# A change to a kernel

A Trainium2 kernel in Tile for eight cores. Each change is traced through the code before it is run; then its result is given, and at the end why.

## The inputs

From the reference program:

~~~python
D_MODEL = 1024
BATCH = 1
SEQ = 2048
DEPTH = 1
HEAD_DIM = 64
W_A = D_MODEL // 4
W_B = D_MODEL // 2
W_C = D_MODEL // 4
NH_A = W_A // HEAD_DIM
NH_B = W_B // HEAD_DIM
NG_C = 4
G_C = W_C // NG_C
N_HEADS_TOTAL = NH_A + NH_B + W_C // HEAD_DIM
MIX_WIDTH = W_A + W_B + W_C
IN_COLS = 2 * W_A + 3 * W_B + W_C
CHUNK = 128
SB_BLOCK = 128
POOL_WINDOWS = (2, 4, 8, 16)
D_FF = ((8 * D_MODEL // 3) + 127) // 128 * 128
CONV_WIDTH = 3
EPS = 1e-6
kernel_name = "hybrid_sgu_stickbreak_pool_convffn"
_drawn_inputs = setup_float32
def setup_float32(seed: int = 0) -> dict:
    key = jax.random.key(0)
    ks = jax.random.split(key, 16)
    f32 = jnp.float32
    def nrm(k, shape, scale):
        return jax.random.normal(k, shape, f32) * scale
    return {
        "x": nrm(ks[0], (BATCH, SEQ, D_MODEL), 1.0),
        "norm1_g": 1.0 + nrm(ks[1], (DEPTH, D_MODEL), 0.05),
        "w_in": nrm(ks[2], (DEPTH, D_MODEL, IN_COLS), D_MODEL ** -0.5),
        "sgu_norm_g": 1.0 + nrm(ks[3], (DEPTH, W_A), 0.05),
        "sgu_w": nrm(ks[4], (DEPTH, NH_A, CHUNK, CHUNK), 0.05),
        "sgu_b": 1.0 + nrm(ks[5], (DEPTH, NH_A, CHUNK), 0.05),
        "pool_w": nrm(ks[6], (DEPTH, NG_C, G_C, G_C), G_C ** -0.5),
        "pool_scale": 1.0 + nrm(ks[7], (DEPTH, W_C), 0.05),
        "mix_norm_g": 1.0 + nrm(ks[8], (DEPTH, MIX_WIDTH), 0.05),
        "w_o": nrm(ks[9], (DEPTH, MIX_WIDTH, D_MODEL), MIX_WIDTH ** -0.5),
        "norm2_g": 1.0 + nrm(ks[10], (DEPTH, D_MODEL), 0.05),
        "w_up": nrm(ks[11], (DEPTH, D_MODEL, 2 * D_FF), D_MODEL ** -0.5),
        "conv_w": nrm(ks[12], (DEPTH, CONV_WIDTH, 2 * D_FF), CONV_WIDTH ** -0.5),
        "conv_b": nrm(ks[13], (DEPTH, 2 * D_FF), 0.01),
        "w_down": nrm(ks[14], (DEPTH, D_FF, D_MODEL), D_FF ** -0.5),
        "final_g": 1.0 + nrm(ks[15], (D_MODEL,), 0.05),
    }
def setup_float32(seed=0):
    import zlib
    import numpy as np
    out = dict(_drawn_inputs(seed))
    spreads = {}
    factors = {'sgu_norm_g': 8.0, 'sgu_b': 7.794, 'pool_scale': 3.039, 'conv_b': 8.0}
    for name, (base, spread) in spreads.items():
        noise = np.random.default_rng([zlib.crc32(name.encode()), seed]).standard_normal(out[name].shape)
        drawn = base * np.exp(spread * noise) if base else spread * noise
        out[name] = __import__('jax').numpy.asarray(drawn.astype(out[name].dtype))
    for name, factor in factors.items():
        out[name] = (out[name] * factor).astype(out[name].dtype)
    return out
def setup_inputs():
    return {k: jnp.asarray(v).astype(jnp.bfloat16) for k, v in setup_float32(0).items()}
~~~

## The kernel

This version passes the check below.

~~~python
from concourse import mybir, bass
F32 = mybir.dt.float32
BF16 = mybir.dt.bfloat16
AF = mybir.ActivationFunctionType
ALU = mybir.AluOpType
AX = mybir.AxisListType
P = 128
GROUPS = [list(range(8))]
EPS = 1e-6
NF = 22
def input_shard_spec():
    return {}
def _after(tc, later, earlier, why):
    tc.add_manual_dep(
        later.ins,
        earlier.ins.name,
        mybir.DependencyInfo(mybir.DependencyClass.NoSync, mybir.DependencyReason.DATA),
        reason=why,
    )
def kernel(tc, ins, outs):
    nc = tc.nc
    mm = nc.tensor.matmul
    out = outs[0]
    x = ins["x"]
    pid_sp = nc.sync.partition_id()
    from contextlib import ExitStack
    with ExitStack() as es:
        const = es.enter_context(tc.sbuf_pool(name="const", bufs=1))
        wts = es.enter_context(tc.sbuf_pool(name="wts", bufs=1))
        act = es.enter_context(tc.sbuf_pool(name="act", bufs=1))
        small = es.enter_context(tc.sbuf_pool(name="small", bufs=1))
        work = es.enter_context(tc.sbuf_pool(name="work", bufs=2))
        pmm = es.enter_context(tc.psum_pool(name="pmm", bufs=2))
        attn_psum = ExitStack()
        psz = attn_psum.enter_context(tc.psum_pool(name="psz", bufs=2))
        pav = attn_psum.enter_context(tc.psum_pool(name="pav", bufs=2))
        reg = es.enter_context(tc.sbuf_pool(name="reg", bufs=1))
        es.enter_context(tc.manual_schedule(engines={mybir.EngineType.PE}))
        class Region:
            def __init__(self, at, end):
                self.at, self.end = at, end
            def tile(self, shape, dtype, name):
                n = 4 if dtype == F32 else 2
                for d in shape[1:]:
                    n *= d
                t = reg.tile(shape, dtype, name=name, offset=self.at)
                self.at += -(-n // 32) * 32
                assert self.at <= self.end, name
                return t
        SP_BYTES, ALL_BYTES, WO_BYTES = 34816, 34816 + 40960, 34816 + 40960 + 16384
        REG_BYTES = WO_BYTES + 16384
        win = Region(SP_BYTES, ALL_BYTES)
        early = Region(9216, SP_BYTES)
        def _sync(later, earlier):
            tc.add_manual_dep(
                later.ins,
                earlier.ins.name,
                mybir.DependencyInfo(mybir.DependencyClass.Sync, mybir.DependencyReason.DATA),
                reason="bulk loads keep out of the way of the exchanges",
            )
        front = ExitStack()
        front.enter_context(tc.manual_schedule(engines={mybir.EngineType.DVE, mybir.EngineType.Activation}))
        xb = [act.tile([P, 1024], BF16, name=f"x{b}") for b in range(2)]
        w_in = ins["w_in"]
        stage = Region(ALL_BYTES, WO_BYTES).tile([P, 8, 1024], BF16, name="stage")
        w_qk = win.tile([P, 8, 8, 128], BF16, name="w_qk")
        w_v = win.tile([P, 8, 512], BF16, name="w_v")
        w_a = win.tile([P, 8, 512], BF16, name="w_a")
        win.at = SP_BYTES + 34816
        w_p = win.tile([P, 8, 256], BF16, name="w_p")
        wi = w_in[0].rearrange("(k p) c -> p k c", p=P)
        send = [early.tile([P, 8, 192], BF16, name=f"send{b}") for b in range(2)]
        early.at = SP_BYTES - 5632
        hT_all = act.tile([P, 2, 8, P], BF16, name="hT", tag="hT")
        hT = [hT_all[:, b, :, :] for b in range(2)]
        rowsg = early.tile([P, P], BF16, name="rowsg")
        rows1 = early.tile([P, P], BF16, name="rows1")
        rows2 = early.tile([P, P], BF16, name="rows2")
        sguw = early.tile([P, 4, P], BF16, name="sguw")
        xh = early.tile([P, 1024], BF16, name="xh")
        hTh = act.tile([P, 8, P], BF16, name="hTh", tag="yT1")
        heat = Region(0, 9216).tile([P, 512], BF16, name="heat")
        nc.vector.memset(heat[:], 1.0)
        warm = pav.tile([P, 512], F32, name="warm", tag="av")
        def heating(n):
            for _ in range(n):
                mm(warm[:], heat[:, 0:128], heat[:], start=True, stop=True)
        heating(12)
        nc.vector.memset(rowsg[:], 0.0)
        nc.vector.memset(rows1[:], 0.0)
        nc.vector.memset(rows2[:], 0.0)
        pid_v = nc.vector.partition_id()
        nc.scalar.dma_start(out=rowsg[0:8, :], in_=ins["norm1_g"][0].rearrange("(k p) -> k p", p=P))
        def load_x(b):
            nc.sync.dma_start(out=xb[b][:], in_=x[0, bass.ds(pid_sp * 128 + 1024 * b, 128), :])
        load_x(0)
        for c in range(4):
            nc.sync.dma_start(out=stage[:, 2 * c:2 * c + 2, :], in_=wi[:, 2 * c:2 * c + 2, 512:1536])
            if c == 2:
                load_x(1)
        nc.gpsimd.memset(xh[:], 0.0)
        for c in range(2):
            nc.sync.dma_start(out=w_v[:, 4 * c:4 * c + 4, :], in_=wi[:, 4 * c:4 * c + 4, 1536:2048])
        for c in range(2):
            nc.sync.dma_start(out=w_a[:, 4 * c:4 * c + 4, :], in_=wi[:, 4 * c:4 * c + 4, 0:512])
        nc.sync.dma_start(out=xh[0:16, :], in_=x[0, bass.ds(((pid_sp + 15) & 15) * 128 + 112, 16), :])
        nc.sync.dma_start(out=xh[16:32, :], in_=x[0, bass.ds(pid_sp * 128 + 1008, 16), :])
        second = []
        def dma2(**kw):
            second.append(nc.sync.dma_start(**kw))
        cw = ins["conv_w"]
        dma2(out=rows1[8:16, :], in_=ins["norm2_g"][0].rearrange("(k p) -> k p", p=P))
        dma2(out=rows1[16:24, :], in_=ins["mix_norm_g"][0].rearrange("(k p) -> k p", p=P))
        dma2(out=rows1[24:28, :], in_=ins["sgu_b"][0])
        dma2(out=sguw[:], in_=ins["sgu_w"][0].rearrange("h t s -> t h s"))
        sgug = const.tile([P, 256], BF16, name="sgug")
        dma2(out=sgug[:], in_=ins["sgu_norm_g"][0].partition_broadcast(P))
        dma2(out=w_p[:], in_=wi[:, :, 2048:2304])
        pscale = const.tile([P, 256], BF16, name="pscale")
        dma2(out=pscale[:], in_=ins["pool_scale"][0].partition_broadcast(P))
        poolw = const.tile([P, 2, 64], BF16, name="poolw")
        for g in range(4):
            dma2(out=poolw[64 * (g % 2):64 * (g % 2) + 64, g // 2, :], in_=ins["pool_w"][0, g])
        dma2(out=rows1[28:72, :], in_=ins["conv_b"][0].rearrange("(k p) -> k p", p=P))
        dma2(out=rows1[72:116, :], in_=cw[0, 0].rearrange("(k p) -> k p", p=P))
        dma2(out=rows2[0:44, :], in_=cw[0, 1].rearrange("(k p) -> k p", p=P))
        dma2(out=rows2[44:88, :], in_=cw[0, 2].rearrange("(k p) -> k p", p=P))
        fing = const.tile([P, 1024], BF16, name="fing")
        dma2(out=fing[:], in_=ins["final_g"][:].partition_broadcast(P))
        wup_d = ins["w_up"][0].rearrange("(k p) c -> p k c", p=P)
        NG = 6
        w_up = []
        late = Region(SP_BYTES, ALL_BYTES)
        g2reg = Region(WO_BYTES, REG_BYTES)
        bulk = []
        def bulk_dma(out_, in_):
            d = nc.sync.dma_start(out=out_, in_=in_)
            if len(bulk) >= 2:
                _sync(d, bulk[-2])
            for g in gate:
                _sync(d, g)
            bulk.append(d)
        gate = []
        def hold(inst):
            gate[:] = [inst]
        def load_up(g):
            n = min(4, NF - 4 * g) * P
            pair = []
            for h in range(2):
                t = (wts if g < 2 else g2reg if g == 2 else late).tile([P, 8, n], BF16, name=f"wup{g}_{h}")
                for k in range(0, 8, 4):
                    bulk_dma(t[:, k:k + 4, :], wup_d[:, k:k + 4, 2816 * h + 512 * g:2816 * h + 512 * g + n])
                pair.append(t)
            w_up.append(pair)
        def select01(t, pattern, base, cm, op=ALU.is_ge, inv=0.0, src=1.0):
            nc.gpsimd.memset(t, src)
            nc.gpsimd.affine_select(out=t, in_=t, pattern=pattern, compare_op=op, fill=inv, base=base, channel_multiplier=cm)
        ident = const.tile([P, P], BF16, name="ident")
        select01(ident[:], [[1, P]], 0, -1, op=ALU.is_equal)
        shift = const.tile([P, P], BF16, name="shift")
        select01(shift[:], [[1, P]], -64, -1, op=ALU.is_equal)
        tri = const.tile([P, P], BF16, name="tri")
        select01(tri[:], [[-1, P]], 0, 1, src=-8.0)
        never = const.tile([P, P], BF16, name="never")
        select01(never[:], [[1, P]], 0, -1, op=ALU.is_gt, inv=-1e30, src=0.0)
        nhalf = const.tile([P, 8], F32, name="nhalf")
        nc.gpsimd.memset(nhalf[:], -0.5)
        idx8 = small.tile([P, 8], F32, name="idx8")
        nc.gpsimd.iota(idx8[:], pattern=[[1, 8]], base=0, channel_multiplier=0, allow_small_or_imprecise_dtypes=True)
        gv = const.tile([P, 8], F32, name="gv")
        tp = pmm.tile([P, P], BF16, name="tpv", tag="mm")
        nc.tensor.transpose(tp[:], rowsg[:], ident[:])
        nc.vector.tensor_copy(gv[:], tp[:, 0:8])
        g1 = gv[:]
        def rms_scale(src, name):
            scr = work.tile([P, 1024], BF16, name="scr", tag="scr", bufs=1)
            ss = small.tile([P, 1], F32, name=f"ss_{name}")
            nc.scalar.activation(scr[:], src, AF.Square, scale=1.0 / 32, accum_out=ss[:])
            ms = small.tile([P, 1], F32, name=f"ms_{name}")
            nc.vector.tensor_scalar(ms[:], ss[:], EPS, None, ALU.add)
            rs = small.tile([P, 1], F32, name=f"rs_{name}")
            nc.gpsimd.tensor_tensor(rs[:], ms[:], nhalf[:, 0:1], ALU.pow)
            return rs
        def transpose_scale(src, dst, g, n=P, parts=(0, 1)):
            for c in parts:
                tp = pmm.tile([P, 4, P], BF16, name="tp", tag="mm")
                for k in range(4):
                    nc.tensor.transpose(tp[:, k, :], src[:, 512 * c + P * k:512 * c + P * k + P], ident[:])
                last = nc.vector.tensor_tensor(dst[:, 4 * c:4 * c + 4, :], tp[:, :, 0:n], g[:, 4 * c:4 * c + 4].unsqueeze(2).to_broadcast([P, 4, n]), ALU.mult)
            return last
        nc.gpsimd.memset(hTh[:], 0.0)
        def scaled(src, name):
            rs = rms_scale(src[:], name)
            xn = work.tile([P, 1024], BF16, name="xn")
            nc.vector.tensor_scalar(xn[:], src[:], rs[:], None, ALU.mult)
            return xn
        recv_all = act.tile([P, 16, 192], BF16, name="recv_all", tag="recv_gT")
        recv = [recv_all[:, 8 * b:8 * b + 8, :] for b in range(2)]
        def arrange(copy, c, q):
            copy(w_qk[:, 2 * c:2 * c + 2, :, 64 * q:64 * q + 64], stage[:, 2 * c:2 * c + 2, 512 * q:512 * q + 512].rearrange("p k (h d) -> p k h d", d=64))
        def qk_part(b, k):
            if k == 0:
                qk_ps[b] = [pav.tile([P, 4, P], F32, name="psqk", tag="av") for _ in range(2)]
            for h in range(8):
                mm(qk_ps[b][h // 4][:, h % 4, :], w_qk[:, k, h, :], hT[b][:, k, :], start=(k == 0 and h % 4 == 0), stop=(k == 7), skip_group_check=True)
        def qk_out(b):
            nc.vector.tensor_copy(send[b][:, 0:4, 0:128], qk_ps[b][0][:])
            nc.scalar.copy(send[b][:, 4:8, 0:128], qk_ps[b][1][:])
        def v_part(b):
            v_mm(b, range(8))
            send_qkv(b)
        def v_mm(b, ks):
            if ks[0] == 0:
                v_ps[b] = pmm.tile([P, 512], F32, name="pv", tag="mm")
            for k in ks:
                mm(v_ps[b][:], hT[b][:, k, :], w_v[:, k, :], start=(k == 0), stop=(k == 7))
        def send_qkv(b):
            pv = v_ps[b]
            sent = nc.vector.tensor_copy(send[b][:, :, 128:192], pv[:].rearrange("p (h d) -> p h d", d=64))
            if b == 0:
                for d in second:
                    _sync(d, sent)
            with tc.collective(replica_groups=GROUPS, shared_outs=[recv[b]], sems=1, stream=f"qkv{b}") as cc:
                inc = cc.remote_dma_broadcast_einops(recv[b], send[b][:], remote_sem=cc.sems[0], rearrange="R P S F -> S P R F")
                cc.wait_inc(cc.sems[0], inc, acquire=[recv[b]])
        qk_ps, v_ps = [None, None], [None, None]
        xn0 = scaled(xb[0], "x0")
        heating(2)
        arrange(nc.scalar.copy, 0, 1)
        arrange(nc.vector.tensor_copy, 0, 0)
        normed = transpose_scale(xn0, hT[0], g1)
        arrange(nc.scalar.copy, 1, 1)
        arrange(nc.vector.tensor_copy, 1, 0)
        heating(4)
        for k in range(4):
            qk_part(0, k)
        arrange(nc.scalar.copy, 2, 1)
        arrange(nc.vector.tensor_copy, 2, 0)
        for k in range(4, 6):
            qk_part(0, k)
        xn1 = scaled(xb[1], "x1")
        arrange(nc.vector.tensor_copy, 3, 0)
        arrange(nc.vector.tensor_copy, 3, 1)
        transpose_scale(xn1, hT[1], g1)
        for k in range(6, 8):
            qk_part(0, k)
        qk_out(0)
        breg = Region(WO_BYTES, REG_BYTES)
        ph = breg.tile([P, 256], BF16, name="ph")
        def halo_square():
            scr = work.tile([P, 1024], BF16, name="scr", tag="scr", bufs=1)
            halo_ss = small.tile([P, 1], F32, name="ss_xh")
            nc.scalar.activation(scr[:], xh[:], AF.Square, scale=1.0 / 32, accum_out=halo_ss[:])
            halo_rs.append(halo_ss)
        def halo_rate():
            ms = small.tile([P, 1], F32, name="ms_xh")
            nc.vector.tensor_scalar(ms[:], halo_rs[0][:], EPS, None, ALU.add)
            halo_rs[0] = small.tile([P, 1], F32, name="rs_xh")
            nc.gpsimd.tensor_tensor(halo_rs[0][:], ms[:], nhalf[:, 0:1], ALU.pow)
        def halo_scale():
            xn = work.tile([P, 1024], BF16, name="xn")
            nc.vector.tensor_scalar(xn[:], xh[:], halo_rs[0][:], hmask[:], ALU.mult, ALU.mult)
            halo_rs.append(xn)
        def halo_t(c):
            transpose_scale(halo_rs[1], hTh[:, :, 0:32], g1, 32, (c,))
        halo_rs = []
        def halo_pool():
            php = pmm.tile([P, 256], F32, name="php", tag="mm")
            for k in range(8):
                mm(php[:], hTh[:, k, :], w_p[:, k, :], start=(k == 0), stop=(k == 7))
            nc.vector.tensor_copy(ph[:], php[:])
        gelus = []
        btiles = [
            {
                n: breg.tile(shape, dt, name=f"{n}{b}")
                for n, shape, dt in (
                    ("uv", [P, 512], F32), ("sqv", [P, 4, 64], F32), ("vg", [P, 256], BF16),
                    ("yac", [P, 8, 64], F32), ("pb", [P, 256], BF16), ("dT", [P, 2, P], BF16), ("yn", [P, 512], BF16),
                )
            }
            for b in range(2)
        ]
        rates = {}
        def head_rate(src, name):
            sq = work.tile([P, 8, 64], F32, name="sq", tag="scr", bufs=1)
            nc.scalar.activation(sq[:], src, AF.Square, scale=0.125)
            ss = small.tile([P, 8], F32, name=f"hs_{name}")
            nc.vector.tensor_reduce(ss[:], sq[:], AX.X, ALU.add)
            nc.vector.tensor_scalar(ss[:], ss[:], EPS, None, ALU.add)
            rates[name] = small.tile([P, 8], F32, name=f"hr_{name}")
            nc.gpsimd.tensor_tensor(rates[name][:], ss[:], nhalf[:], ALU.pow)
        def head_scale(src, dst, name):
            nc.vector.tensor_tensor(dst, src, rates[name][:].unsqueeze(2).to_broadcast([P, 8, 64]), ALU.mult)
        pas = [None, None]
        def gate_in(b, part):
            if part == 0:
                pas[b] = pav.tile([P, 512], F32, name="pa", tag="av")
            for k in range(2 * part, 2 * part + 2):
                mm(pas[b][:], hT[b][:, k, :], w_a[:, k, :], start=(k == 0), stop=(k == 7))
            if part == 3:
                nc.vector.tensor_copy(btiles[b]["uv"][:], pas[b][:])
        def gelu(b):
            uv = btiles[b]["uv"]
            gelus.append(nc.scalar.activation(uv[:], uv[:], AF.Gelu))
        def pool_in(b):
            pp = pmm.tile([P, 256], F32, name="pp", tag="mm")
            for k in range(8):
                mm(pp[:], hT[b][:, k, :], w_p[:, k, :], start=(k == 0), stop=(k == 7))
            nc.vector.tensor_copy(btiles[b]["pb"][:], pp[:])
        sgu_rs = []
        def sgu_square(b):
            uv, sq = btiles[b]["uv"], btiles[b]["sqv"]
            v4 = uv[:, 256:512].rearrange("p (h d) -> p h d", d=64)
            nc.vector.tensor_tensor(sq[:], v4, v4, ALU.mult)
            ss = small.tile([P, 4], F32, name=f"sgs{b}")
            nc.vector.tensor_reduce(ss[:], sq[:], AX.X, ALU.add)
            nc.vector.tensor_scalar(ss[:], ss[:], 1.0 / 64, EPS, ALU.mult, ALU.add)
            rs = small.tile([P, 4], F32, name=f"sgr{b}")
            nc.gpsimd.tensor_tensor(rs[:], ss[:], nhalf[:, 0:4], ALU.pow)
            sgu_rs.append(rs)
        def sgu_scale(b):
            uv, sq, vg = btiles[b]["uv"], btiles[b]["sqv"], btiles[b]["vg"]
            v4 = uv[:, 256:512].rearrange("p (h d) -> p h d", d=64)
            nc.vector.tensor_tensor(sq[:], v4, sgu_rs[b][:].unsqueeze(2).to_broadcast([P, 4, 64]), ALU.mult)
            nc.vector.tensor_tensor(vg[:], sq[:].rearrange("p h d -> p (h d)"), sgug[:], ALU.mult)
        def sgu_mix(b):
            bt = btiles[b]
            uv, vg, yac = bt["uv"], bt["vg"], bt["yac"]
            pss = pmm.tile([P, 4, 64], F32, name="pss", tag="mm")
            for h in range(4):
                mm(pss[:, h, :], wmT[:, h, :], vg[:, 64 * h:64 * h + 64], start=(h == 0), stop=True, skip_group_check=True)
            nc.vector.tensor_tensor(yac[:, 0:4, :], pss[:], sgub.unsqueeze(2).to_broadcast([P, 4, 64]), ALU.add)
            nc.vector.tensor_tensor(yac[:, 0:4, :], yac[:, 0:4, :], uv[:, 0:256].rearrange("p (h d) -> p h d", d=64), ALU.mult)
        def gate_rate(b):
            head_rate(btiles[b]["yac"][:], f"ac{b}")
        def gate_scale(b):
            head_scale(btiles[b]["yac"][:], btiles[b]["yn"][:].rearrange("p (h d) -> p h d", d=64), f"ac{b}")
        def sgu_out(b):
            yn = btiles[b]["yn"]
            tp = pmm.tile([P, 4, P], BF16, name="tpy", tag="mm")
            for k in range(4):
                nc.tensor.transpose(tp[:, k, :], yn[:, P * k:P * k + P], ident[:])
            for a in range(2):
                gsl = gm[:, 6 * a:6 * a + 2].unsqueeze(2).to_broadcast([P, 2, P])
                nc.vector.tensor_tensor(yT[b][:, 6 * a:6 * a + 2, :], tp[:, 2 * a:2 * a + 2, :], gsl, ALU.mult)
        def pool_mix(b):
            bt = btiles[b]
            pb, dT = bt["pb"], bt["dT"]
            for q in range(2):
                pd = pmm.tile([P, 2, P], F32, name="pd", tag="mm")
                mm(pd[:], pb[:, P * q:P * q + P], band[b][:, 2 * q:2 * q + 2, :], start=True, stop=False)
                mm(pd[:, :, 0:16], ph[:, P * q:P * q + P], hband[b][:, 2 * q:2 * q + 2, :], start=False, stop=True)
                nc.vector.tensor_copy(dT[0:64, q, :], pd[0:64, 0, :])
                nc.vector.tensor_copy(dT[64:128, q, :], pd[64:128, 1, :])
        def pool_out(b):
            dT, yac = btiles[b]["dT"], btiles[b]["yac"]
            pc = pmm.tile([P, 2, P], F32, name="pc", tag="mm")
            for q in range(2):
                mm(pc[:, q, :], dT[:, q, :], pw[:, q, :], start=(q == 0), stop=True, skip_group_check=True)
            nc.vector.tensor_copy(yac[:, 4:8, :], pc[:].rearrange("p q (h d) -> p (q h) d", d=64))
        spp = [Region(0, 9216), Region(9216, SP_BYTES)]
        q2 = [None, None]
        sp = {}
        barrier = []
        yb_recv = [act.tile([P, 8, 64], BF16, name=f"ybr{b}") for b in range(2)]
        def phase(insts_prev, inst):
            for p_ in insts_prev:
                _after(tc, inst, p_, "activation table order")
        shifted = []
        areg = Region(SP_BYTES, ALL_BYTES)
        acc = {}
        def attn_prep(b):
            t = act.tile([P, 1024], BF16, name=f"q2_{b}", tag=f"qx{b}")
            for c in range(2):
                ps = psz.tile([P, 512], F32, name="psq", tag="z") if b == 0 else pmm.tile([P, 512], F32, name="psq", tag="mm")
                shifted.append(mm(ps[:], shift[:], recv[b][:, 4 * c:4 * c + 4, 0:128], start=True, stop=True))
                copy = nc.vector.tensor_copy if c == 0 else nc.scalar.copy
                copy(t[:, 512 * c:512 * c + 512], ps[:])
            for i in range(8 * b + 7, 8 * b - 1, -1):
                lo = 128 * i - 1024 * b
                a = areg.tile([P, 1024 - lo], BF16, name=f"acc{i}")
                nc.sync.dma_start(out=a[64:128, :], in_=t[64:128, lo:1024])
                nc.gpsimd.memset(a[0:64, 0:128], 0.0)
                acc[b, i] = a[:]
            if b == 1:
                a = areg.tile([P, 8, 1024], BF16, name="accs")
                nc.sync.dma_start(out=a[64:128, :, :], in_=t[64:128, :].unsqueeze(1).to_broadcast([64, 8, 1024]))
                for i in range(8):
                    acc[b, i] = a[:, i, :]
            q2[b] = t
        def kmat(i):
            return recv[i // 8][:, i % 8, 0:128]
        def chunks(lo):
            return [(max(lo, 512 * c), 512 * c + 512) for c in range(2) if 512 * c + 512 > lo]
        def attn_soft(b, i):
            lo = max(0, 128 * i - 1024 * b)
            ps = psz.tile([P, 1024], F32, name="z1", tag="z")
            for a, e in chunks(lo):
                mm(ps[:, a:e], kmat(i), q2[b][:, a:e], start=True, stop=True, skip_group_check=True)
            if i >= 8 * b:
                mm(ps[:, lo:lo + 128], ident[:], never[:], start=False, stop=True, skip_group_check=True)
            t = spp[b].tile([P, 1024 - lo], BF16, name=f"sp{b}_{i}")
            last = nc.scalar.activation(t[:], ps[:, lo:1024], AF.Softplus, scale=0.125)
            sp[b, i] = t
            if i > 0:
                sums.append((b, i, t, 1024 - lo))
            phase(barrier, last)
            softs.append(last)
        def add_sums(b, i, t, w):
            fold = work.tile([64, 1024], BF16, name="fold", bufs=2)
            nxt = acc[b, i - 1][0:64, -w:]
            nc.gpsimd.tensor_copy(fold[:, 0:w], t[64:128, :])
            if i == 8 * b + 7:
                nc.vector.tensor_tensor(nxt, fold[:, 0:w], t[0:64, :], ALU.add)
            else:
                nc.vector.tensor_tensor(fold[:, 0:w], fold[:, 0:w], t[0:64, :], ALU.add)
                nc.vector.tensor_tensor(nxt, acc[b, i][0:64, :], fold[:, 0:w], ALU.add)
        softs, exps = [], []
        def scores(b, i):
            lo = max(0, 128 * i - 1024 * b)
            s = sp[b, i]
            ps = psz.tile([P, 1024], F32, name="z2", tag="z")
            for a, e in chunks(lo):
                mm(ps[:, a:e], kmat(i), acc[b, i][:, a - lo:e - lo], start=True, stop=False, skip_group_check=True)
            if i >= 8 * b:
                mm(ps[:, lo:lo + 128], ident[:], never[:], start=False, stop=False, skip_group_check=True)
            for a, e in chunks(lo):
                mm(ps[:, a:e], tri[:], s[:, a - lo:e - lo], start=False, stop=True, skip_group_check=True)
            att = work.tile([P, 1024], BF16, name="att", bufs=3)
            ex = nc.scalar.activation(att[:, lo:1024], ps[:, lo:1024], AF.Exp, scale=0.125)
            phase(barrier, ex)
            exps.append(ex)
            return att
        av = [None, None]
        def values(b, i, att):
            if i == 8 * b + 7:
                av[b] = pav.tile([P, 8, 64], F32, name="av", tag="av")
            lo = max(0, 128 * i - 1024 * b)
            for j in range(7, lo // 128 - 1, -1):
                mm(av[b][:, j, :], att[:, 128 * j:128 * j + 128], recv[i // 8][:, i % 8, 128:192], start=(i == 8 * b + 7 and j == 7), stop=(i == 0), skip_group_check=True)
        def send_y(b):
            ysend = work.tile([P, 8, 64], BF16, name="ybs", tag="th")
            head_scale(av[b][:], ysend[:], f"b{b}")
            with tc.collective(replica_groups=GROUPS, shared_outs=[yb_recv[b]], sems=1, stream=f"y{b}") as cc:
                inc = cc.remote_dma_broadcast_einops(yb_recv[b], ysend[:], remote_sem=cc.sems[0], rearrange="R P S F -> S P R F")
                cc.wait_inc(cc.sems[0], inc, acquire=[yb_recv[b]])
        x2 = [None, None]
        halo = [act.tile([P, 9, 16], BF16, name=f"halo{b}") for b in range(2)]
        nc.gpsimd.memset(halo[0][:, 0, :], 0.0)
        def mix_t(b):
            tp = pmm.tile([P, 4, P], BF16, name="tpb", tag="mm")
            yb = yb_recv[b].rearrange("p h d -> p (h d)")
            for k in range(4):
                arrived = nc.tensor.transpose(tp[:, k, :], yb[:, P * k:P * k + P], ident[:])
            nc.vector.tensor_tensor(yT[b][:, 2:6, :], tp[:], gm[:, 2:6].unsqueeze(2).to_broadcast([P, 4, P]), ALU.mult)
            x2[b] = act.tile([P, 1024], F32, name=f"x2_{b}", tag=f"qx{b}")
            hold(arrived)
        def mix_o(b, c):
            po = pmm.tile([P, 512], F32, name="po", tag="mm")
            order = (2, 3, 4, 5, 0, 1, 6, 7) if b == 0 else (0, 1, 6, 7, 2, 3, 4, 5)
            for n, k in enumerate(order):
                mm(po[:], yT[b][:, k, :], w_o[:, k, 512 * c:512 * c + 512], start=(n == 0), stop=(n == 7))
            nc.vector.tensor_tensor(x2[b][:, 512 * c:512 * c + 512], po[:], xb[b][:, 512 * c:512 * c + 512], ALU.add)
        mixed = [None, None]
        def mix_rate(b):
            rates[f"m{b}"] = rms_scale(x2[b][:], f"m{b}")
        def mix_scale(b):
            mixed[b] = work.tile([P, 1024], BF16, name="xn")
            nc.vector.tensor_scalar(mixed[b][:], x2[b][:], rates[f"m{b}"][:], None, ALU.mult)
        def mix_norm(b):
            transpose_scale(mixed[b], h2T[b][:, :, 2:130], g2)
            hs = small.tile([P, 8, 2], BF16, name=f"hs{b}")
            nc.vector.tensor_copy(hs[:], h2T[b][:, :, 128:130])
            if b == 1:
                nc.vector.tensor_copy(halo[1][:, 0, :], halo[0][:, 8, :])
            dst = halo[b][:, 1:9, :]
            with tc.collective(replica_groups=GROUPS, shared_outs=[dst], sems=1, stream=f"halo{b}") as cc:
                inc = cc.remote_dma_broadcast_einops(dst, hs[:].rearrange("p k c -> p (k c)"), remote_sem=cc.sems[0], repeat="R p f -> S p R f")
                cc.wait_inc(cc.sems[0], inc, acquire=[dst])
        def halo_in(b):
            nc.vector.tensor_copy(h2T[b][:, :, 0:2], halo[b][:, bass.ds(pid_v, 1), :].rearrange("p o (k c) -> p (o k) c", c=2))
        gT = [None]
        ffn_last = [None]
        silus = []
        pending, taps = [], []
        def last_tap():
            while taps:
                dst, src, w, t1 = taps.pop(0)
                nc.vector.scalar_tensor_tensor(dst, src, w, t1, ALU.mult, ALU.add)
        def finish():
            while pending:
                j0, hs, nh, zc = pending.pop(0)
                th = work.tile([P, 2, 2, P], BF16, name="th", tag="th")
                phase(exps, nc.scalar.activation(th[:, :, 0:nh], zc[0][:, :, 0:nh], AF.Silu))
                nc.vector.tensor_tensor(gT[0][:, j0:j0 + 2, hs], th[:, :, 0:nh], zc[1][:, :, 0:nh], ALU.mult)
        def ffn(u, halves):
            if gT[0] is None:
                gT[0] = act.tile([P, NF, 2, P], BF16, name="gT", tag="recv_gT")
            hs = slice(halves[0], halves[-1] + 1)
            nh = len(halves)
            g, j0 = u // 2, 2 * u
            zc = [work.tile([P, 2, 2, P], BF16, name=f"zc{h}") for h in range(2)]
            for j in (j0, j0 + 1):
                jj = j - 4 * g
                for h in range(2):
                    pu = pff.tile([P, 2, 130], F32, name="pu", tag="pu")
                    for k in range(8):
                        ffn_last[0] = mm(pu[:, 0:nh, :], w_up[g][h][:, k, P * jj:P * jj + P], h2T_all[:, hs, k, :], start=(k == 0), stop=(k == 7), skip_group_check=True)
                    w0, w1, w2, bb = conv_scalars(h, j)
                    t1 = work.tile([P, 2, P], F32, name="t1", bufs=3)[:, 0:nh]
                    nc.scalar.activation(t1, pu[:, 0:nh, 2:130], AF.Identity, scale=w2, bias=bb)
                    nc.vector.scalar_tensor_tensor(t1, pu[:, 0:nh, 1:129], w1, t1, ALU.mult, ALU.add)
                    last_tap()
                    taps.append((zc[h][:, j - j0, 0:nh], pu[:, 0:nh, 0:128], w0, t1))
                if j == j0:
                    finish()
            pending.append((j0, hs, nh, zc))
        ereg = Region(SP_BYTES, ALL_BYTES)
        def down(b):
            every = ereg.tile([P, 8, 1024], BF16, name=f"every{b}")
            x3 = x2[b]
            for c in range(2):
                pd = pmm.tile([P, 512], F32, name="pdn", tag="mm")
                for j in range(NF):
                    mm(pd[:], gT[0][:, j, b, :], w_dn[min(j // 7, 2)][:, j - 7 * min(j // 7, 2), 512 * c:512 * c + 512], start=(j == 0), stop=(j == NF - 1))
                nc.vector.tensor_tensor(x3[:, 512 * c:512 * c + 512], pd[:], x2[b][:, 512 * c:512 * c + 512], ALU.add)
            rs = rms_scale(x3[:], f"f{b}")
            o = work.tile([P, 1024], BF16, name="o", tag="scr", bufs=1)
            nc.vector.scalar_tensor_tensor(o[:], x3[:], rs[:], fing[:], ALU.mult, ALU.mult)
            with tc.collective(replica_groups=GROUPS, shared_outs=[every[:]], sems=1, stream=f"out{b}") as cc:
                inc = cc.remote_dma_broadcast_einops(every[:], o[:], remote_sem=cc.sems[0], repeat="R p f -> S p R f")
                cc.wait_inc(cc.sems[0], inc, acquire=[every[:]])
            nc.sync.dma_start(out=out[0, 1024 * b:1024 * b + 1024, :].rearrange("(r p) f -> p r f", p=P), in_=every[:])
        pos = const.tile([P, 4, 16], F32, name="pos")
        setup = nc.gpsimd.iota(pos[:], pattern=[[0, 4], [1, 16]], base=1, channel_multiplier=0, allow_small_or_imprecise_dtypes=True)
        _after(tc, setup, normed, "activations first")
        pidf = const.tile([P, 1], F32, name="pidf")
        pid128 = small.tile([P, 1], F32, name="pid128")
        hmask = const.tile([P, 1], F32, name="hmask")
        hm = small.tile([P, 1], F32, name="hm")
        _after(tc, nc.gpsimd.memset(hm[:], 1.0), normed, "activations first")
        nc.gpsimd.affine_select(out=hm[:], in_=hm[:], pattern=[[0, 1]], compare_op=ALU.is_ge, fill=0.0, base=-16, channel_multiplier=1)
        band = [win.tile([P, 4, P], BF16, name=f"band{b}") for b in range(2)]
        hband = [breg.tile([P, 4, 16], BF16, name=f"hband{b}") for b in range(2)]
        b01 = early.tile([P, 4, P], BF16, name="b01")
        h01 = [early.tile([P, 4, 16], BF16, name=f"h01_{b}") for b in range(2)]
        invc = early.tile([P, 4, 16], F32, name="invc")
        tmpb = early.tile([P, 4, 16], F32, name="tmpb")
        WINDOWS = (2, 4, 8, 16)
        _after(tc, nc.gpsimd.memset(b01[:], 1.0), normed, "activations first")
        nc.gpsimd.affine_select(out=b01[:], in_=b01[:], pattern=[[0, 4], [1, P]], compare_op=ALU.is_ge, fill=0.0, base=0, channel_multiplier=-1)
        for b in range(2):
            select01(h01[b][:], [[0, 4], [0, 16]], 15 + 16 * b, -1)
        for g, w in enumerate(WINDOWS):
            nc.gpsimd.affine_select(out=b01[:, g, :], in_=b01[:, g, :], pattern=[[-1, P]], compare_op=ALU.is_ge, fill=0.0, base=w - 1, channel_multiplier=1)
            for b in range(2):
                nc.gpsimd.affine_select(out=h01[b][:, g, :], in_=h01[b][:, g, :], pattern=[[-1, 16]], compare_op=ALU.is_ge, fill=0.0, base=w - 17 - 16 * b, channel_multiplier=1)
        def bands():
            nc.vector.tensor_copy(pidf[:], idx8[:, bass.ds(pid_v, 1)])
            nc.vector.tensor_scalar(pid128[:], pidf[:], 128.0, None, ALU.mult)
            nc.vector.tensor_tensor(hmask[:], hm[:], pidf[:], ALU.max)
            nc.vector.tensor_scalar(hmask[:], hmask[:], 1.0, None, ALU.min)
            for g, w in enumerate(WINDOWS):
                nc.vector.tensor_scalar(invc[:, g, :], pos[:, g, :], pid128[:], float(w), ALU.add, ALU.min)
            nc.vector.reciprocal(invc[:], invc[:])
            nc.vector.tensor_tensor(tmpb[:], b01[:, :, 0:16], invc[:], ALU.mult)
            for g, w in enumerate(WINDOWS):
                nc.vector.scalar_tensor_tensor(band[1][:, g, :], b01[:, g, :], 1.0 / w, ident[:], ALU.mult, ALU.subtract)
                nc.vector.tensor_scalar(hband[1][:, g, :], h01[1][:, g, :], 1.0 / w, None, ALU.mult)
        def bands_first():
            nc.vector.tensor_copy(band[0][:], band[1][:])
            nc.vector.tensor_tensor(band[0][:, :, 0:16], tmpb[:], ident[:, 0:16].unsqueeze(1).to_broadcast([P, 4, 16]), ALU.subtract)
            nc.vector.tensor_tensor(hband[0][:], h01[0][:], invc[:], ALU.mult)
        pw = const.tile([P, 2, P], BF16, name="pw")
        nc.gpsimd.memset(pw[:], 0.0)
        def pool_weights():
            for g in range(4):
                a, q = 64 * (g % 2), g // 2
                nc.vector.tensor_tensor(pw[a:a + 64, q, a:a + 64], poolw[a:a + 64, q, :], pscale[a:a + 64, 64 * g:64 * g + 64], ALU.mult)
        v_part(0)
        halo_square()
        table = small.tile([P, 1], F32, name="table")
        nc.scalar.activation(table[:], nhalf[:, 0:1], AF.Softplus)
        bands()
        for k in range(6):
            qk_part(1, k)
        attn_prep(0)
        for k in range(6, 8):
            qk_part(1, k)
        qk_out(1)
        halo_rate()
        bands_first()
        sums = []
        def settle(n):
            while len(sums) > n:
                add_sums(*sums.pop(0))
        ahead = {
            6: [lambda: v_mm(1, range(0, 4))],
            5: [lambda: v_mm(1, range(4, 8)), lambda: send_qkv(1)],
            4: [halo_scale],
            3: [lambda: gate_in(0, 0), lambda: gate_in(0, 1)],
            2: [pool_weights],
            1: [lambda: attn_prep(1)],
        }
        for i in range(7, -1, -1):
            attn_soft(0, i)
            for fn in ahead.get(i, ()):
                fn()
            settle(2)
        gate_in(0, 2)
        gate_in(0, 3)
        vec = const.tile([P, 256], F32, name="vec")
        wmT = const.tile([P, 4, P], BF16, name="wmT")
        def vectors():
            for i, r in enumerate((rows1, rows2)):
                tp = pmm.tile([P, P], BF16, name="tpv", tag="mm")
                nc.tensor.transpose(tp[:], r[:], ident[:])
                nc.vector.tensor_copy(vec[:, P * i:P * i + P], tp[:])
        def gates():
            tp = pmm.tile([P, 4, P], BF16, name="tpw", tag="mm")
            for h in range(4):
                nc.tensor.transpose(tp[:, h, :], sguw[:, h, :], ident[:])
            nc.vector.tensor_copy(wmT[:], tp[:])
            nc.gpsimd.affine_select(out=wmT[:], in_=wmT[:], pattern=[[0, 4], [1, P]], compare_op=ALU.is_ge, fill=0.0, base=0, channel_multiplier=-1)
        fill = {
            12: [lambda: floor(0)],
            11: [vectors],
            10: [gates],
            8: [lambda: floor(1)],
            7: [lambda: gate_in(1, 0)],
            6: [lambda: gate_in(1, 1)],
            5: [lambda: gate_in(1, 2)],
            4: [lambda: gate_in(1, 3)],
        }
        def floor(b):
            k = recv[b][0:64, :, 0:128]
            nc.vector.tensor_scalar(k, k, 0.0, -8.0, ALU.mult, ALU.add)
        for i in range(15, -1, -1):
            attn_soft(1, i)
            for fn in fill.get(i, ()):
                fn()
            settle(5)
        gelu(0)
        gelu(1)
        phase(softs, gelus[0])
        phase(softs, gelus[1])
        _after(tc, nc.scalar.activation(table[:], nhalf[:, 0:1], AF.Exp), gelus[1], "activation table order")
        pool_in(0)
        pool_in(1)
        halo_t(0)
        halo_t(1)
        g2, gm = vec[:, 8:16], vec[:, 16:24]
        sgub = vec[:, 24:28]
        def conv_scalars(h, j):
            f = 22 * h + j
            return vec[:, 72 + f:73 + f], vec[:, 128 + f:129 + f], vec[:, 172 + f:173 + f], vec[:, 28 + f:29 + f]
        barrier = list(gelus)
        hold(shifted[2])
        for g in range(2):
            load_up(g)
        w_o = Region(ALL_BYTES, WO_BYTES).tile([P, 8, 1024], BF16, name="w_o")
        for k in range(0, 8, 2):
            bulk_dma(w_o[:, k:k + 2, :], ins["w_o"][0].rearrange("(k p) c -> p k c", p=P)[:, k:k + 2, :])
        fill = {
            (0, 7): [halo_pool],
            (0, 6): [lambda: pool_mix(0), lambda: settle(4)],
            (0, 4): [lambda: pool_mix(1), lambda: settle(3)],
            (0, 3): [lambda: sgu_square(0)],
            (0, 2): [lambda: pool_out(0)],
            (0, 1): [lambda: sgu_scale(0), lambda: settle(2)],
            (0, 0): [lambda: pool_out(1)],
            (1, 15): [lambda: head_rate(av[0][:], "b0")],
            (1, 14): [lambda: sgu_mix(0)],
            (1, 12): [lambda: send_y(0)],
            (1, 11): [lambda: gate_rate(0)],
            (1, 10): [lambda: settle(1)],
            (1, 9): [lambda: gate_scale(0), lambda: sgu_square(1)],
            (1, 8): [lambda: mix_t(0)],
            (1, 7): [lambda: sgu_out(0), lambda: sgu_scale(1)],
            (1, 6): [lambda: mix_o(0, 0), lambda: sgu_mix(1)],
            (1, 5): [lambda: mix_o(0, 1), lambda: gate_rate(1)],
            (1, 4): [lambda: mix_rate(0), lambda: settle(0)],
            (1, 3): [lambda: mix_scale(0), lambda: gate_scale(1)],
            (1, 2): [lambda: mix_norm(0)],
            (1, 1): [lambda: sgu_out(1)],
            (1, 0): [lambda: halo_in(0)],
        }
        yT = [act.tile([P, 8, P], BF16, name=f"yT{b}", tag=f"yT{b}") for b in range(2)]
        h2T_all = act.tile([P, 2, 8, 130], BF16, name="h2T", tag="hT")
        h2T = [h2T_all[:, b, :, :] for b in range(2)]
        behind = None
        for b in range(2):
            for i in range(8 * b + 7, -1, -1):
                att = scores(b, i)
                if behind:
                    values(*behind)
                for fn in fill.get((b, i), ()):
                    fn()
                behind = (b, i, att)
        values(*behind)
        held = Region(0, 9216).tile([P, 8, 64], F32, name="held")
        nc.vector.tensor_copy(held[:], av[1][:])
        av[1] = held
        head_rate(av[1][:], "b1")
        attn_psum.close()
        pff = es.enter_context(tc.psum_pool(name="pff", bufs=6, reuse_waits="tile"))
        ffn(0, (0,))
        send_y(1)
        ffn(1, (0,))
        load_up(2)
        ffn(2, (0,))
        mix_t(1)
        ffn(3, (0,))
        mix_o(1, 0)
        mix_o(1, 1)
        load_up(3)
        mix_rate(1)
        ffn(4, (0,))
        mix_scale(1)
        ffn(5, (0,))
        mix_norm(1)
        ffn(6, (0,))
        halo_in(1)
        ffn(7, (0,))
        ffn(0, (1,))
        hold(ffn_last[0])
        for g in range(4, NG):
            load_up(g)
        wdn_d = ins["w_down"][0].rearrange("(k p) c -> p k c", p=P)
        dreg = Region(0, SP_BYTES)
        w_dn = []
        for c in (0, 7):
            w_dn.append(dreg.tile([P, 7, 1024], BF16, name=f"wdn{c}"))
            for k in (0, 2, 4):
                n = 3 if k == 4 else 2
                bulk_dma(w_dn[-1][:, k:k + n, :], wdn_d[:, c + k:c + k + n, :])
        w_dn.append(Region(ALL_BYTES, WO_BYTES).tile([P, 8, 1024], BF16, name="wdn14"))
        for k in range(0, 8, 2):
            bulk_dma(w_dn[-1][:, k:k + 2, :], wdn_d[:, 14 + k:16 + k, :])
        for u in range(1, 8):
            ffn(u, (1,))
        for u in range(8, 11):
            ffn(u, (0, 1))
        last_tap()
        finish()
        down(0)
        down(1)
        front.close()
~~~

## The check

Each version is built for the chip and then run in the instruction-level simulator with its race detector on. The run must end, and the outputs must be finite and agree with the reference within bounds. A version can fail by a data race, a semaphore race, a deadlock, NaN or inf, wrong values, a read of memory that it has not written, or a refusal by the build. The simulator fills memory that was never written with NaN and refuses most reads of bytes that still belong to an earlier tile. Tile gives a tile its slot at its first write; tiles of one tag take their slots in the order in which the code first writes them, while other ready work may be reordered; a deadlock over slots is found when the kernel is built. The race detector takes semaphore waits and drains, with what follows from them, as order. Queue order serves between TensorE's matmuls and transposes, except in the row-tile case below; on another engine it does not order a compute instruction's write after an earlier compute instruction's read, whatever the distance. It also counts as data races, when nothing orders them, two engines on one PSUM bank and 32-partition quadrant, reads included; two matmuls from different row tiles of one tiling mode into one bank and quadrant; and two Pool instructions in which different Q7 cores both read or both write the same 16 partitions, the cores being counted from each operand's start partition. A wait on an engine's compute instruction covers its earlier compute instructions. Most reads of SBUF or PSUM bytes last written under another tensor's name are refused, padding included.

## Change 1, to the kernel above

~~~diff
--- before.py
+++ after.py
@@ -1,4 +1,6 @@
 from concourse import mybir, bass
+from concourse.libnrt import PhysicalAddress, get_dma_mask_from_physical
+from concourse.replica_groups import logical_to_physical_core_id
 F32 = mybir.dt.float32
 BF16 = mybir.dt.bfloat16
 AF = mybir.ActivationFunctionType
@@ -519,17 +521,35 @@
         def down(b):
             every = ereg.tile([P, 8, 1024], BF16, name=f"every{b}")
             x3 = x2[b]
+            o = work.tile([P, 1024], BF16, name="o", tag="o", bufs=1)
+            scr = work.tile([P, 1024], BF16, name="scr", tag="scr", bufs=1)
+            ss = small.tile([P, 2], F32, name=f"ss_f{b}")
             for c in range(2):
+                half = slice(512 * c, 512 * c + 512)
                 pd = pmm.tile([P, 512], F32, name="pdn", tag="mm")
                 for j in range(NF):
-                    mm(pd[:], gT[0][:, j, b, :], w_dn[min(j // 7, 2)][:, j - 7 * min(j // 7, 2), 512 * c:512 * c + 512], start=(j == 0), stop=(j == NF - 1))
-                nc.vector.tensor_tensor(x3[:, 512 * c:512 * c + 512], pd[:], x2[b][:, 512 * c:512 * c + 512], ALU.add)
-            rs = rms_scale(x3[:], f"f{b}")
-            o = work.tile([P, 1024], BF16, name="o", tag="scr", bufs=1)
-            nc.vector.scalar_tensor_tensor(o[:], x3[:], rs[:], fing[:], ALU.mult, ALU.mult)
+                    mm(pd[:], gT[0][:, j, b, :], w_dn[min(j // 7, 2)][:, j - 7 * min(j // 7, 2), half], start=(j == 0), stop=(j == NF - 1))
+                nc.vector.tensor_tensor(x3[:, half], pd[:], x2[b][:, half], ALU.add)
+                nc.scalar.activation(scr[:, half], x3[:, half], AF.Square, scale=1.0 / 32, accum_out=ss[:, c:c + 1])
+                if c == 0:
+                    nc.vector.tensor_tensor(o[:, half], x3[:, half], fing[:, half], ALU.mult)
+            ms = small.tile([P, 1], F32, name=f"ms_f{b}")
+            nc.vector.scalar_tensor_tensor(ms[:], ss[:, 0:1], EPS, ss[:, 1:2], ALU.add, ALU.add)
+            rs = small.tile([P, 1], F32, name=f"rs_f{b}")
+            nc.gpsimd.tensor_tensor(rs[:], ms[:], nhalf[:, 0:1], ALU.pow)
+            nc.scalar.activation(o[:, 0:512], o[:, 0:512], AF.Copy, scale=rs[:])
+            nc.vector.scalar_tensor_tensor(o[:, 512:1024], x3[:, 512:1024], rs[:], fing[:, 512:1024], ALU.mult, ALU.mult)
             with tc.collective(replica_groups=GROUPS, shared_outs=[every[:]], sems=1, stream=f"out{b}") as cc:
-                inc = cc.remote_dma_broadcast_einops(every[:], o[:], remote_sem=cc.sems[0], repeat="R p f -> S p R f")
-                cc.wait_inc(cc.sems[0], inc, acquire=[every[:]])
+                for arm in tc.SwitchCoreId([mybir.EngineType.Pool], n=128):
+                    rank = arm.logical % 8
+                    def core(r):
+                        return logical_to_physical_core_id(arm.logical - rank + r, arm.node_id_4)
+                    zero = core(0)
+                    pa = PhysicalAddress.from_phys(zero, node_id=arm.node_id_4)
+                    cc.remote_dma(every[:, rank, :], o[:], remote_sem=cc.sems[0], pid=pa.pnc, routing_id=pa.rid,
+                                  dma_engine_mask=get_dma_mask_from_physical(core(rank), zero))
+                    if rank == 0:
+                        cc.wait_inc(cc.sems[0], sum(get_dma_mask_from_physical(core(r), zero).bit_count() for r in range(8)), acquire=[every[:]])
             nc.sync.dma_start(out=out[0, 1024 * b:1024 * b + 1024, :].rearrange("(r p) f -> p r f", p=P), in_=every[:])
         pos = const.tile([P, 4, 16], F32, name="pos")
         setup = nc.gpsimd.iota(pos[:], pattern=[[0, 4], [1, 16]], base=1, channel_multiplier=0, allow_small_or_imprecise_dtypes=True)
~~~

### Trace

1. The diff, in order.
 - Hunk 1 imports `PhysicalAddress`, `get_dma_mask_from_physical` and `logical_to_physical_core_id`.
 - Hunk 2 gives `o` its own tag "o" in `work` (bufs=1). It allocates `scr` inside `down`, and `ss` becomes `[P, 2]`.
 - The column loop uses `half`. It squares each half on ScalarE into `ss[:, c:c + 1]` and writes `x3*fing` into the first half of `o` early.
 - `ms` is formed by one `scalar_tensor_tensor` and `rs` by a Pool pow. The first half of `o` is scaled on ScalarE, the second half on VectorE.
 - The broadcast becomes one `cc.remote_dma` per core, addressed to `zero = core(0)`. `wait_inc` sits under `if rank == 0`. The final store of `every` is unchanged.

2. Space: `o` used to share "scr", so `work` grows by 2048 bytes. Do the pools still fit?
 - const: 512+512+256+2048+4·256+32+32+512+1024+256+32+32+512 = 6784.
 - wts: four tiles of 8192 = 32768.
 - act: x 4096, hT tag 4160, two yT 4096, recv_gT 11264, two qx 8192, ybr 2048, halo 576, in all 34432.
 - small: 39 names of 32 bytes = 1248. The two-column `ss_f` still takes 32.
 - work: scr 2048, xn 4096, fold 4096, att 6144, th 2048, zc 4096, t1 3072, o 2048 = 27648.
 - reg: 34816+40960+16384+16384 = 108544.
 - The sum is 211424, against 208 KiB = 212992, the usable size that the Trainium skill's SBUF page gives after the descriptor scratch. It fits by 1568 bytes.

3. The norm: is the mean square still right? Each half squares `x/32`, so `ss[:, 0:1]` and `ss[:, 1:2]` sum squares divided by 1024. `(ss0 + EPS) + ss1` equals the earlier `ss + EPS`. Both columns are written by `accum_out` before the VectorE read, and Tile tracks that dependence. The pow with `nhalf` gives the inverse root as before. The value stands.

4. The first half of `o`: at c=0 VectorE writes `x3*fing` in bf16, and ScalarE later multiplies in place by `rs`, with a write-then-read that Tile orders. One additional bf16 rounding occurs, about 2^-9 relative. `AF.Copy` with a per-partition scale is an affine the skill allows as a `[128,1]` pointer operand. After the loop the VectorE write covers columns 512 to 1023. All 1024 columns are filled before the send.

5. Slots and manual order on VectorE and ScalarE: can "o" or "scr" deadlock? `down(1)` first writes `o` after its c=0 matmuls and needs the slot of `down(0)`'s `o`, whose last reader is the send on Pool. That send depends on ScalarE and VectorE instructions issued earlier in `down(0)`, not on anything of `down(1)`. For "scr", ScalarE's squares of `down(0)` come before those of `down(1)`. No cycle appears.

6. PSUM: `pd` uses tag "mm" with two buffers. VectorE still alone reads `pd`; the square reads `x3` in SBUF. ScalarE adds no PSUM access, and each group's 22 matmuls run j=0 start to j=21 stop. No new bank sharing.

7. The exchange on core rank 0: each arm has `rank = arm.logical % 8`, and its core sends `o` into `every[:, rank, :]` at `zero`. For r=0, 3 and 7 the destination slices are rows 0, 3 and 7, each 2048 bytes wide, so they are disjoint. The expected count is the sum over r of the bit counts of the same masks that the senders use, `get_dma_mask_from_physical(core(r), zero)`. All eight slices of core 0 arrive before the wait is met, and the store there is behind the acquire. How readiness is signalled inside the collective is not printed.

8. The exchange on ranks 1 to 7: who writes their `every`? Take rank 3. Its `remote_dma` writes only at `pa.pnc`, which is `core(0)`. The seven other arms also target `core(0)`. Nothing addresses rank 3's own SBUF. Before the change `remote_dma_broadcast_einops(..., repeat="R p f -> S p R f")` filled every core's tile.

9. Which wait went with it? `cc.wait_inc` is reached only under `rank == 0`. On rank 3 no count is expected and none arrives, so it does not hang there. Control goes on to the unconditional `nc.sync.dma_start(out=out[0, 1024 * b:...], in_=every[:])`. That line reads 8·1024 bf16, 16384 bytes per partition.

10. What lies in those bytes on rank 3? `ereg = Region(SP_BYTES, ALL_BYTES)` puts `every0` at 34816 to 51199 and `every1` at 51200 to 67583. `late` starts at the same 34816, and `load_up(3)` puts `wup3_0` at 34816 and `wup3_1` at 43008, 8192 bytes each. `wup4` follows from 51200. So `every0` overlays weight group 3 (`wup3`) and `every1` group 4 (`wup4`), both fully written by bulk loads and never rewritten under the name `every`.

11. Could another line close this? `shared_outs=[every[:]]` names a destination but is not a printed local write. The acquire is inside the rank 0 arm. No memset or copy touches `every`. On seven of eight cores the store therefore reads bytes last written as `wup3_0`/`wup3_1`. The check refuses such a read. Unrefused, those cores would store weights as output. Whether the run examines outputs of cores beyond rank 0 is not printed, and nor is how a collective marks its shared outputs on cores that do not acquire.

12. Weighing: space, norm arithmetic, slots, PSUM and rank 0's count hold. The certain fault on every schedule is the store of `every` on ranks 1 to 7, whose tile no core writes. It is met at the first output store of `down(0)`, as a read of another tile's bytes. Wrong values would follow only if that read were let through. The remaining chance of passing rests on the collective's unprinted marking of its outputs and on which cores are checked.

Verdict before the run: it reads memory that it has not written, or goes out of bounds (chance of passing: 32 in 100).

### Result

The version read memory that it had not written, or went out of bounds.

~~~text
concourse.bass_interp.WorkerFailure: Worker process crashed during simulation: 3 (exit code 1), 4 (exit code 1)
Worker 3 raised RuntimeError: Attempt to read data for sbuf tensor every0_2579 (id: 362) accessed memory that's potentially conflicting with
- wup3_0_1659 (line 48, id: 241)
- wup3_1_1662 (line 48, id: 242)
~~~

## Trying a fix

Steps 8 to 10 found it: workers 3 and 4 crashed, and worker 3's store of every0_2579 (id 362) meets wup3_0_1659 (241) and wup3_1_1662 (242). Only core 0 is sent data, so the store must be confined to rank 0.

~~~diff
--- before.py
+++ after.py
@@ -551,5 +551,7 @@
                     if rank == 0:
                         cc.wait_inc(cc.sems[0], sum(get_dma_mask_from_physical(core(r), zero).bit_count() for r in range(8)), acquire=[every[:]])
-            nc.sync.dma_start(out=out[0, 1024 * b:1024 * b + 1024, :].rearrange("(r p) f -> p r f", p=P), in_=every[:])
+            for arm in tc.SwitchCoreId([mybir.EngineType.Pool], n=128):
+                if arm.logical % 8 == 0:
+                    nc.gpsimd.dma_start(out=out[0, 1024 * b:1024 * b + 1024, :].rearrange("(r p) f -> p r f", p=P), in_=every[:])
         pos = const.tile([P, 4, 16], F32, name="pos")
         setup = nc.gpsimd.iota(pos[:], pattern=[[0, 4], [1, 16]], base=1, channel_multiplier=0, allow_small_or_imprecise_dtypes=True)
~~~

Ranks 1 to 7 no longer read `every`. On rank 0 the store comes after the first switch's join, so it waits for the announced total of all eight slices. Pool issues it because the printed switch already branches on Pool; no space is added. The open risks are a second switch with empty arms, the engine-mask count, which no run has yet shown to match, and a comparison of the output on other cores, which would defeat the gather itself. Chance of passing: 66 in 100.

The patched version passed the check.

The run confirms the fault and the cure: ranks 1 to 7 no longer read `every`, rank 0 keeps the gather, and the check needs no store of `out` on the other seven. The patched version was not run on a chip. The patched lines serve both `down(0)` and `down(1)`. The patch also moves the store from SP to Pool.

## Why change 1 failed

The deciding rule is the stated check: most reads of SBUF or PSUM bytes last written under another tensor's name are refused, this store's among them. Before the change, the `repeat="R p f -> S p R f"` push filled `every` on every core, and that protected the unconditional store. A wait cannot replace it: on cores 1 to 7 the join pads the count, so the wait is met without any row having arrived.

On a chip the unguarded store would copy `w_up` weights into `out` on seven cores. That output is wrong there; the patched version writes none there.

The trace in hindsight. The decision came in steps 8 to 10. Two steps err without changing the verdict. Step 2 counts `const` 512 bytes short: `vec` is `[P, 256]` in F32, 1024 bytes, as is `wmT`, so `const` is 7296, the sum 211936, and about 900 bytes remain. Step 9 is right that rank 3 does not hang, but its reason is wrong: the store after the join does wait for rank 0's count, and the join pads rank 3's arm up to it. The result settles one doubt of step 11: `shared_outs=[every[:]]` did not make the bytes count as written on a core that receives nothing. Its other doubt, which cores' outputs are examined, is answered by the patched version: it stores `out` on rank 0 alone and passes, so the check needs no output from the other seven. Step 7 left the collective's ready signalling open as unprinted.

To carry over. When a broadcast to all cores becomes a send to one core, check every later read of the receive buffer on the cores that no longer receive, and whose bytes lie under it there.
